# A change to a kernel

A Trainium2 kernel in raw Bass. Each change is traced through the code before it is run; then its result is given, and at the end why.

## The inputs

From the reference program:

~~~python
D_MODEL = 1024
BATCH = 1
SEQ = 1024
DEPTH = 1
D_MIX = D_MODEL
HEAD_DIM = 64
N_Q_HEADS = 8
N_KV_HEADS = 2
Q_PER_KV = N_Q_HEADS // N_KV_HEADS
D_ATTN = N_Q_HEADS * HEAD_DIM
D_CONV = D_MIX - D_ATTN
CONV_WIDTH = 31
WINDOW = 128
BLOCK = 128
N_BUCKETS = 32
MAX_EXACT = N_BUCKETS // 2
MAX_DISTANCE = 128
D_FF = int(math.ceil(8 * D_MODEL / 3 / 256) * 256)
EPS = 1e-6
D_Q = N_Q_HEADS * HEAD_DIM
D_KV = N_KV_HEADS * HEAD_DIM
D_IN = D_Q + 2 * D_KV + 2 * D_CONV
CHUNK = 64
Q_BLOCK = 128
MEM_LEN = 256
MLA_HEADS = 4
MLA_Q_RANK = 256
MLA_KV_RANK = 128
MLA_NOPE = 64
MLA_ROPE = 32
MLA_V = 128
ROPE_THETA = 10000.0
FOX_HEADS = 4
FOX_DIM = 64
CHK_HEADS = 4
CHK_DIM = 64
CHK_LEFT = 8
BAND = (CHK_LEFT + 1) * CHUNK
REL_MAX = 128
REL_SIZE = (CHUNK - 1) + REL_MAX + 1
A_WIDTH = MLA_HEADS * MLA_V
B_WIDTH = FOX_HEADS * FOX_DIM
C_WIDTH = CHK_HEADS * CHK_DIM
MIX_WIDTH = A_WIDTH + B_WIDTH + C_WIDTH
IN_WIDTH = sum(IN_SIZES)
CROSS_HEADS = 4
CROSS_DIM = 128
def setup_inputs(seed=0):
    out = dict(first_inputs(seed))
    for name, value in second_inputs(seed + 1).items():
        if name != "x":
            out[name + "_2"] = value
    return out
def setup_inputs(seed=0):
    import zlib
    import numpy as np
    out = dict(_drawn_inputs(seed))
    spreads = {}
    factors = {'attn_sinks': 8.0,
     'q_norm_2': 6.653,
     'norm_cross_2': 8.0,
     'norm_mem_2': 8.0,
     'norm_ffn_2': 2.757}
    for name, (base, spread) in spreads.items():
        noise = np.random.default_rng([zlib.crc32(name.encode()), seed]).standard_normal(out[name].shape)
        drawn = base * np.exp(spread * noise) if base else spread * noise
        out[name] = jnp.asarray(drawn.astype(out[name].dtype))
    for name, factor in factors.items():
        out[name] = (out[name] * factor).astype(out[name].dtype)
    return out
~~~

## The kernel

This version passes the check below. Parts that the changes do not touch are left out, as marked.

~~~python
import math
from contextlib import ExitStack
import numpy as np
import concourse.bass as bass
from concourse import mybir
F32 = mybir.dt.float32
F32R = mybir.dt.float32r
ACT = mybir.ActivationFunctionType
ALU = mybir.AluOpType
AX = mybir.AxisListType
S = 1024
D = 1024
NT = 8
# ... lines 14 to 19 left out
KB = 1024
RT = D ** -0.5
RING = 5
SCRATCH = 1024
class Signal:
    def __init__(self, port, sem, step=1):
        self.port, self.sem, self.step, self.n, self.at = port, sem, step, 0, {}
    def up(self, key):
        self.n += self.step
        self.at[key] = self.n
        if self.port is not None:
            self.port.newest = (self, key)
        return self.sem, self.step
# ... lines 33 to 41 left out
    def wait_ge(self, signal, key):
        if self.counting:
            return
        value = signal.at[key]
        if self.met.get(signal.sem.name, 0) < value:
            self.met[signal.sem.name] = value
            self.e.wait_ge(signal.sem, value)
# ... lines 49 to 54 left out
def constants():
    ident = np.eye(128, dtype=np.float32)
# ... lines 57 to 80 left out
def weight_chunks(I, t2):
    plan, first = [], {}
    def cols(w, c0, nk=8, n=128):
        src = w[:, c0:c0 + n].rearrange("(k p) c -> p k c", p=128)
        plan.append((nk * n, [(lambda s: s[:, 0:nk * n].rearrange("p (k c) -> p k c", k=nk), src)]))
    def rows(w, ks, ranges):
        width = sum(b - a for a, b in ranges)
# ... lines 88 to 113 left out
        first[name] = len(plan)
# ... lines 115 to 158 left out
        src = I["w_uq_2"][0][k * 128:(k + 1) * 128, :].rearrange("p (h c) -> p h c", h=4)
        for a, b, at in ((0, 96, 0), (80, 96, 96), (64, 80, 112)):
# ... lines 161 to 188 left out
def build(nc, ctx, I, out_dram):
    BASE = 16512
    off = {"stage": BASE, "wh": BASE + 8 * KB, "wl": BASE + (8 + 4 * RING) * KB}
# ... lines 192 to 197 left out
    def sb(name, shape, at, dt=F32):
        return nc.alloc_sbuf_tensor_at(name, shape, dt, offset=at)
    def big(name, shape, kb, dt=F32):
        return sb(name, shape, off["big"] + int(kb * KB), dt)
    P = ctx.enter_context(nc.psum_tensor("P", [128, 8, 512], F32))
    PF = P[:, :, :].rearrange("p b n -> p (b n)")
    stage = [sb(f"stage{i}", [128, 1024], off["stage"] + 4 * KB * i) for i in range(2)]
    WH = [sb(f"wh{i}", [128, 1024], off["wh"] + 4 * KB * i, F32R) for i in range(RING)]
    WL = [sb(f"wl{i}", [128, 1024], off["wl"] + 4 * KB * i, F32R) for i in range(RING)]
    WS = [sb(f"ws{i}", [128, 1024], off["wl"] + 4 * KB * i) for i in range(RING)]
    stage += [sb("stage2", [128, 1024], off["sg"]), big("stage3", [128, 1024], 72)]
    AH = sb("ah", [128, 8, 1024], off["ah"], F32R)
    AL = sb("al", [128, 8, 1024], off["al"], F32R)
    SG = [sb(f"sg{i}", [128, 512], off["sg"] + 2 * KB * i) for i in range(2)]
    at = off["small"]
# ... lines 213 to 217 left out
    ident, nhalf, epsc, sinks, nsink = (smalls[n] for n in ("ident", "nhalf", "epsc", "sinks", "nsink"))
    stats, causal, fbias = smalls["stats"], smalls["causal"], smalls["fbias"]
    ra = smalls["ra"][:, :].rearrange("p (a b) -> p a b", a=2)
    PE, AC, DV, PL = Port(), Port(), Port(), Port()
    SP = Port()
    engines = (PE, AC, DV, PL)
    def signal(port, name, step=1):
# ... lines 225 to 227 left out
    mm, tp, sc, pv = (signal(PE, "pe_" + n) for n in ("products", "transposes", "scores", "values"))
    wh, ah, cp, ex, sq, gl = (signal(AC, "act_" + n) for n in (
# ... lines 230 to 259 left out
    def col(at, n=1):
# ... lines 261 to 263 left out
    plan, first = weight_chunks(I, t2_dram)
# ... lines 265 to 309 left out
        for before in ring_before[user]:
# ... lines 311 to 333 left out
        before = slot_before[n]
# ... lines 335 to 342 left out
    def load_to(c):
        e = SP.e
        while loaded[0] < min(c + 1, len(plan)):
# ... lines 346 to 351 left out
            for dst, src in plan[n][1]:
                e.dma_start(dst(stage[place(n)]), src).then_inc(*l_stage[place(n)].up(n))
            loaded[0] += 1
    def send_to(c):
        e = AC.e
        while sent[0] < min(c + 1, len(plan)):
            n = sent[0]
            if in_sevens(n)[0] is None and in_downs(n)[0] is None:
                AC.wait_ge(l_stage[place(n)], n)
                ring_free(AC, (None, n))
                e.activation(WH[n % RING][:, 0:plan[n][0]], stage[place(n)][:, 0:plan[n][0]], ACT.Copy).then_inc(*wh.up(n))
# ... lines 363 to 392 left out
    def transposes(src, n, key, banks, ready):
        e = PE.e
        for g in range(0, n, 4):
            b, w = banks[g // 4], min(4, n - g)
            claim(b, al, (key, g))
            PE.wait_ge(l_const, "ident")
# ... lines 399 to 402 left out
    def transposed_hi(n, key, banks, t, k0, free=()):
        e = AC.e
        for g in range(0, n, 4):
# ... lines 406 to 409 left out
            e.activation(AH[:, k0 + g:k0 + g + w, 128 * t:128 * t + 128],
                         P[:, b, 0:128 * w].rearrange("p (k c) -> p k c", k=w), ACT.Copy).then_inc(*ah.up((key, g)))
    def transposed_lo(n, key, banks, t, k0):
        e = DV.e
        for g in range(0, n, 4):
            b, w = banks[g // 4], min(4, n - g)
            DV.wait_ge(ah, (key, g))
# ... lines 417 to 423 left out
    def columns_group(key, i, th, c, b, freed, rows, nk=8, last=1):
        claim(b, *freed)
        PE.wait_ge(*lows(c))
        wait_rows(PE, rows)
        W, w = WH[c % RING], WL[c % RING]
# ... lines 429 to 434 left out
    def columns_part(key, i, th, c, b, freed, rows, ks):
        if ks[0] == 0:
            claim(b, *freed)
            PE.wait_ge(*lows(c))
            wait_rows(PE, rows)
        W, w = WH[c % RING], WL[c % RING]
# ... lines 441 to 467 left out
    class Pass:
# ... lines 469 to 553 left out
        def freed(self, t):
# ... lines 555 to 595 left out
        kk, at = {"B11": (k, 0), "B21": (4 + k, 0), "B22": (4 + k, 512), "T1": (k, 512)}[op]
        return AH[:, kk, at:at + 512], AL[:, kk, at:at + 512]
    class PairedPass(Pass):
# ... lines 599 to 617 left out
        def bank(self, b):
# ... lines 619 to 635 left out
        def turn_act(self, u, banks):
            AC.wait_ge(mm, (self.name, 1, u))
            for i, op in enumerate(("B11", "B21")):
                AC.wait_ge(tp, ((self.name, u), 4 * i))
                AC.e.activation(self.whole(op, u), self.bank(banks[i]), ACT.Copy).then_inc(*cp.up((self.name, op, u)))
            for i, op in enumerate(("B11", "B21")):
                AC.wait_ge(cp, (self.name, op, u))
                AC.e.activation(self.part(op, u)[0], self.whole(op, u), ACT.Copy).then_inc(
                    *ah.up(((self.name, u), 4 * i)))
        def turn_dve(self, u, banks):
            for i, op in enumerate(("B11", "B21")):
                hi, lo = self.part(op, u)
                DV.wait_ge(ah, ((self.name, u), 4 * i))
                DV.e.tensor_tensor(lo, self.whole(op, u), hi.bitcast(F32), ALU.subtract).then_inc(
                    *al.up(((self.name, u), 4 * i)))
        def late_act(self, u):
            AC.wait_ge(tp, ((self.name, u + 4), 4))
            AC.wait_ge(mm, (self.name, 1, u + 4))
            AC.e.activation(self.part("B22", u)[0], self.bank(self.late_banks(u)[1]), ACT.Copy).then_inc(
                *ah.up((self.name, "B22", u)))
        def late_dve(self, u):
# ... lines 657 to 662 left out
            DV.wait_ge(ah, (self.name, "B22", u))
# ... lines 664 to 675 left out
        def upper_act(self, op, u):
# ... lines 677 to 681 left out
            AC.e.activation(self.part(op, u)[0], self.whole(op, u), ACT.Copy).then_inc(*ah.up((self.name, op, u)))
        def lower_dve(self, op, u):
            hi, lo = self.part(op, u)
            DV.wait_ge(ah, (self.name, op, u))
# ... lines 686 to 693 left out
    def rows_pe(ps, base, orders, slot, ready, last_turn=None):
# ... lines 695 to 783 left out
    def input_loads():
# ... lines 785 to 789 left out
        e.dma_start(ident[:, :], I["c_ident"]).then_inc(*l_const.up("ident"))
# ... lines 791 to 855 left out
    def u_units(c):
        base = first["u"] + 2 * c
        for th in range(2):
            for i in range(2):
                freed = (gl, ("u", c, th)) if i == 0 else (ev, ("u", c, th))
# ... lines 861 to 919 left out
    def one_tap(c, w, a, b):
        e = DV.e
        src, dst = hp[:, c, w + a:w + b], acc[:, c, a:b]
        key = (c, w) if b - a == 1024 else (c, w, a)
        if w == 0:
# ... lines 925 to 930 left out
            e.tensor_scalar(dst, src, cwt[:, c, 0:1], cwt[:, c, 31:32], ALU.mult, ALU.add).then_inc(*tap.up(key))
        else:
            DV.wait_ge(tap, last_tap[c])
            e.scalar_tensor_tensor(dst, src, cwt[:, c, w:w + 1], dst, ALU.mult, ALU.add).then_inc(*tap.up(key))
# ... lines 935 to 938 left out
    def mixer1_act():
# ... lines 940 to 986 left out
        for i, name in enumerate(KVQ):
# ... lines 988 to 991 left out
            if name == "q0":
                for g in range(2):
                    AC.wait_ge(tp, ("v1", g))
                    e.activation(v1[:, 4 * g:4 * g + 4, :], P[:, 2 + g, :].rearrange("p (t d) -> p t d", t=4),
                                 ACT.Copy).then_inc(*cp.up(("v1", g)))
# ... lines 997 to 1063 left out
    memx = [sb(f"memx{i}", [128, 1024], off["ah"] + (24 + 4 * i) * KB) for i in range(2)]
# ... lines 1065 to 1095 left out
        at = 128 + 48 * (n % 3)
        return [col(at + 8 * i, 8) for i in range(6)]
    def conv_cols(tb):
        at = 280 + 10 * (tb % 4)
# ... lines 1100 to 1113 left out
    def swa_pe():
        e = PE.e
        def scores(i):
            n, g = swa[i]
            W, b = swa_width(i), i % 2
# ... lines 1119 to 1127 left out
        def turns(i):
            W, b = swa_width(i), 3 + i % 2
            nb = W // 128
            claim(b, *((ev if swa_on_dve(i) else cp), ("swa_pt", i)))
            PE.wait_ge(ex, ("swa", i))
# ... lines 1133 to 1137 left out
        def values(i):
# ... lines 1139 to 1151 left out
            ins.then_inc(*pv.up(("swa", i)))
# ... lines 1153 to 1168 left out
        def mem_key(m):
# ... lines 1170 to 1173 left out
            W, w = WH[c % RING], WL[c % RING]
# ... lines 1175 to 1216 left out
    def swa_act():
        e = AC.e
        def turned(i):
            if not swa_on_dve(i):
                AC.wait_ge(tp, ("swa", i))
                if i >= 2:
                    AC.wait_ge(pv, ("swa", i - 2))
                out, in_ = swa_pt_view(i)
                e.activation(out, in_, ACT.Copy).then_inc(*cp.up(("swa_pt", i)))
        def exps(i):
            n, g = swa[i]
            W, s = swa_width(i), s1[i % 3]
# ... lines 1229 to 1233 left out
            ins.then_inc(*ex.up(("swa", i)))
            if g == 3:
                AC.wait_ge(sm, ("swa_es", n))
                e.activation(esum, es, ACT.Exp).then_inc(*ex.up(("swa_es", n)))
        for i in range(N1 + 3):
# ... lines 1239 to 1246 left out
            for tb in conv_step(i):
                AC.wait_ge(tp, ("yc", tb))
                e.activation(yc1[tb][:, :], P[:, SWA_BANK["yc", tb], :], ACT.Copy).then_inc(*cp.up(("yc", tb)))
# ... lines 1250 to 1256 left out
            if 8 <= i <= 11:
# ... lines 1258 to 1260 left out
                e.activation(MH[:, 4 * g:4 * g + 4, 128 * k:128 * k + 128],
                             P[:, SWA_BANK["mem", k, g], :].rearrange("p (k c) -> p k c", k=4), ACT.Copy).then_inc(*ah.up(("mem", k, g)))
            if 13 <= i <= 16:
                m = i - 13
                AC.wait_ge(mm, ("xk", m))
                e.activation(xk_out[:, m, :], P[:, SWA_BANK["xk", m], 0:256], ACT.Copy).then_inc(*cp.up(("xk", m)))
            if i in (18, 20):
                t = (i - 18) // 2
                AC.wait_ge(mm, ("xv", t))
                e.activation(xv_out[:, t, :], P[:, SWA_BANK["xv", t], :], ACT.Copy).then_inc(*cp.up(("xv", t)))
# ... lines 1271 to 1274 left out
    def swa_dve():
        e = DV.e
        def turned(i):
            if swa_on_dve(i):
                DV.wait_ge(tp, ("swa", i))
                DV.wait_ge(pv, ("swa", i - 2))
                out, in_ = swa_pt_view(i)
                e.tensor_copy(out, in_).then_inc(*ev.up(("swa_pt", i)))
        def outputs(n):
            rsum, esum = swa_rows(n)[0:2]
            den, rden = swa_rows(n)[4:6]
            DV.wait_ge(ex, ("swa", 4 * n + 3))
            DV.wait_ge(ex, ("swa_es", n))
# ... lines 1288 to 1291 left out
            DV.wait_ge(pv, ("swa", 4 * n + 3))
# ... lines 1293 to 1297 left out
        def maxima(i):
            n, g = swa[i]
            W, b, s = swa_width(i), i % 2, s1[i % 3]
# ... lines 1301 to 1331 left out
        for i in range(N1 + 3):
# ... lines 1333 to 1336 left out
            if 9 <= i <= 12:
                k, g = (i - 9) // 2, (i - 9) % 2
                DV.wait_ge(ah, ("mem", k, g))
# ... lines 1340 to 1390 left out
    def z_act(th, c):
# ... lines 1392 to 1400 left out
        AC.e.activation(ZH[:, c, cs], ZS[c][:, :], ACT.Copy).then_inc(*ah.up(("z", th, c)))
    def z_dve(th, c):
        cs = slice(512 * th, 512 * th + 512)
        DV.wait_ge(ah, ("z", th, c))
# ... lines 1405 to 1433 left out
    def pw_act():
        e = AC.e
        for th in range(2):
            for m in range(4):
                AC.wait_ge(mm, ("pw", th, m))
                AC.wait_ge(l_kv, "all")
                e.activation(AH[:, 4 + m, 512 * th:512 * th + 512], P[:, PW_BANKS[th][m], :], ACT.Copy).then_inc(
# ... lines 1441 to 1448 left out
    def pw_dve():
        e = DV.e
        for th in range(2):
            for m in range(4):
                cs = slice(512 * th, 512 * th + 512)
                DV.wait_ge(ah, ("pw", th, m))
# ... lines 1455 to 1465 left out
    def stored(port, name):
        for i in range(2):
            port.wait_ge(l_h[i], (name, (2 if name == "ffn1" else 6) + i))
# ... lines 1469 to 1485 left out
    class DownPass(Pass):
# ... lines 1487 to 1517 left out
        def square(self, t, key, cs, s):
            self.junk_free(AC, t)
            AC.e.activation(self.xn_of(t)[:, cs], CR[t][:, cs], ACT.Square, scale=RT, accum_out=s).then_inc(
                *sq.up((self.name, key, t)))
# ... lines 1522 to 1730 left out
    ES = {u: sb(f"es{i}", [128, 512], off["extra"] + 2 * KB * i) for i, u in enumerate(EARLY_SUMS)}
    ES[2, "S2"] = ES[0, "S2"]
    class Ffn:
# ... lines 1734 to 1794 left out
        def freed(self, m, op):
# ... lines 1796 to 1873 left out
        def upper(self, u):
# ... lines 1875 to 1883 left out
            AC.e.activation(hi, src, ACT.Copy).then_inc(*wh.up((self.name, (m, op))))
# ... lines 1885 to 1887 left out
        def copy(self, m):
# ... lines 1889 to 1893 left out
            AC.e.activation(self.block(m, "C22" if m >= 2 else "C12"), P[:, self.banks(m)[0], :], ACT.Copy).then_inc(
                *cp.up((self.name, m, "A11")))
        def copy_last(self, m):
            AC.wait_ge(mm, (self.name, (m, "S4")))
            AC.e.activation(SB[:, 2 + m, :], P[:, self.banks(m)[3], :], ACT.Copy).then_inc(*cp.up((self.name, m, "S4")))
        def silu(self, m, b):
            dst = self.block(m, b)
# ... lines 1901 to 1908 left out
            AC.e.activation(dst, src, ACT.Silu).then_inc(*gl.up((self.name, m, b)))
# ... lines 1910 to 1916 left out
        def act(self):
# ... lines 1918 to 1966 left out
            for u in range(4, len(DOWN) - 1):
# ... lines 1968 to 1970 left out
                if u == DOWN_AT["S1", HF - 1] + LEAD:
                    for key, op, at in (("P1", "A11", 0), ("P5", "S1", 512)):
                        for j in range(4):
                            AC.wait_ge(mm, (self.name, op, j))
                            AC.e.activation(CR[j if op == "A11" else 4 + j][:, at:at + 512],
                                            P[:, self.down_bank(op, j), :], ACT.Copy).then_inc(
# ... lines 1977 to 2013 left out
        def down_upper(self, u):
# ... lines 2015 to 2022 left out
            AC.e.activation(self.rows_place(u)[0], RF[b][:, :], ACT.Copy).then_inc(*ah.up((self.name, "split", u)))
# ... lines 2024 to 2031 left out
            AC.e.activation(self.weight_place(u)[0], self.weight_whole(u), ACT.Copy).then_inc(
# ... lines 2033 to 2062 left out
        def sums(self, m, op):
# ... lines 2064 to 2066 left out
            def times(b, src):
# ... lines 2068 to 2073 left out
                dst = self.block(m, b)
                e.tensor_tensor(dst, x if src is None else src, self.block(m - 1, b), ALU.mult).then_inc(
# ... lines 2076 to 2202 left out
        def down_lower(self, u):
            self.weight_sum(u + 1)
            hi, lo = self.rows_place(u)
            DV.wait_ge(ah, (self.name, "split", u))
# ... lines 2207 to 2212 left out
        def down_dve(self):
# ... lines 2214 to 2220 left out
            def bank(op, j):
# ... lines 2222 to 2369 left out
    ffn1 = Ffn("ffn1", out_pass, ffn1_pass)
    ffn2 = Ffn("ffn2", co_pass, final_pass)
    def head_rows(i):
        at = 326 + 8 * (i % 4)
        return col(at, 4), col(at + 4, 4)
    def head_cols(x):
        at = 358 + 2 * (x % 4)
# ... lines 2377 to 2380 left out
    def turn_bank(key):
        turn_at[key] = 4 + turn_n[0] % 2
        turn_n[0] += 1
# ... lines 2384 to 2389 stand in the diff
        def pt(self, x, g, w):
            return self.turned[x % 2][:, g:g + w, :]
        def at(self, x):
            return x // 4, x % 4
        def view(self, x):
            a, b = self.width(x // 4)
            W, p = b - a, self.pairs[x % len(self.pairs)][0]
            if self.kind == "chunk" and W > 512:
                return W, W // 2, P[:, p:p + 2, 0:W // 2]
# ... lines 2399 to 2404 stand in the diff
            for it in range(self.n + 3):
                if it < self.n:
                    i, h = self.at(it)
                    (W, size, _), a, p = self.view(it), self.width(i)[0], self.pairs[it % len(self.pairs)]
                    claim(p[0], freed, (self.kind, it))
                    if W > 512:
                        claim(p[1], freed, (self.kind, it))
                    self.inputs_ready(PE, it)
                    for w in range(0, W, size):
                        n = min(size, W - w)
                        keys = self.k(h, a + w, a + w + n)
                        for y, part in enumerate(keys):
# ... lines 2417 to 2424 stand in the diff
                        claim(b, ev if self.turns_by_dve(x, g) else cp, (self.kind, "pt", x, g))
# ... lines 2426 to 2435 stand in the diff
                        claim(b, ev, (self.kind, "o", i))
                    for g in range(0, nb, 4):
                        PE.wait_ge(ev if self.turns_by_dve(x, g) else cp, (self.kind, "pt", x, g))
                    for kb in range(nb):
                        ins = e.matmul(P[:, b, self.dv * h:self.dv * h + self.dv], self.pt(x, kb, 1)[:, 0, :],
                                       self.v(h, k0 + kb), start=kb == 0, stop=kb == nb - 1)
                    ins.then_inc(*pv.up((self.kind, x)))
# ... lines 2443 to 2451 left out
        def before_last_turn(self):
            pass
        def filling_act(self, it):
            pass
        def copy_turned(self, port, x):
            nb = self.view(x)[0] // 128
            for g in range(0, nb, 4):
                if (port is DV) != bool(self.turns_by_dve(x, g)):
                    continue
                w = min(4, nb - g)
                port.wait_ge(tp, (self.kind, x, g))
                if x >= 2:
                    port.wait_ge(pv, (self.kind, x - 2))
                dst = self.pt(x, g, w)
                src = P[:, turn_at[(self.kind, x, g)], 0:128 * w].rearrange("p (k c) -> p k c", c=128)
                if port is DV:
                    port.e.tensor_copy(dst, src).then_inc(*ev.up((self.kind, "pt", x, g)))
                else:
                    port.e.activation(dst, src, ACT.Copy).then_inc(*cp.up((self.kind, "pt", x, g)))
        def last_turn(self, x):
            return tp, (self.kind, x, 4 * ((self.view(x)[0] // 128 - 1) // 4))
        def act(self):
            e = AC.e
# ... lines 2475 to 2493 stand in the diff
            for it in range(self.n + 3, self.n + 6):
                self.later_act(it)
            AC.ends(self.kind)
        def square(self, i):
            s, n = group_cols(i)[0], self.nh * self.dv
            AC.wait_ge(ev, (self.kind, "o", i))
            if i >= 2:
                AC.wait_ge(rs, (self.kind, i - 2))
            AC.e.activation(self.junk(i), self.outs[i % len(self.outs)][:, :], ACT.Square, scale=n ** -0.5,
                            accum_out=s).then_inc(*sq.up((self.kind, i)))
        def dve(self):
# ... lines 2505 to 2522 stand in the diff
                                    rden.unsqueeze(2).to_broadcast([128, self.nh, self.dv]),
                                    ALU.mult).then_inc(*ev.up((self.kind, "o", i)))
# ... lines 2525 to 2530 left out
        def turned_dve(self, it):
            pass
# ... lines 2533 to 2535 left out
        def maximum(self, x):
            W, _, src = self.view(x)
            DV.wait_ge(sc, (self.kind, x))
            self.mask(x, W, src)
# ... lines 2540 to 2547 stand in the diff
            DV.e.tensor_scalar(nm, m, -1.0, None, ALU.mult).then_inc(*sm.up((self.kind, "nm", x)))
# ... lines 2549 to 2555 left out
        def scaled(self, i, dst, g):
            DV.wait_ge(rs, (self.kind, i))
            DV.wait_ge(l_gout, "all")
            DV.e.scalar_tensor_tensor(dst, self.outs[i % len(self.outs)][:, :], group_cols(i)[2], g, ALU.mult,
                                      ALU.mult).then_inc(*xn.up((self.kind, i)))
    cv = big("cv", [128, 8, 256], 0)
# ... lines 2562 to 2565 left out
    b2 = big("b2", [128, 4, 640], 40)
    yc = big("yc", [128, 8, 256], 62.5)
    gout = sb("gout", [128, 1024], off["sg"])
    fqs = big("fqs", [128, 4, 1024], 70.5, F32R)
    fk1 = big("fk1", [128, 4, 1024], 16, F32R)
    fk2 = [sb(f"fk2_{i}", [128, 1024], off["extra"] + 4 * KB * i, F32R) for i in range(3)] + [big("fk2_3", [128, 1024], 4, F32R)]
    fb = sb("fb", [128, 4, 1024], off["al"])
    CH = big("ch", [128, 3, 1024], 32, F32R)
    CL = big("cl", [128, 3, 1024], 44, F32R)
    kpe = big("kpe", [128, 1024], 0)
# ... lines 2576 to 2583 stand in the diff
            for p in range(8):
                c, ii = base + p // per, p % per
                PE.wait_ge(*lows(c))
                ins = mm3(P[:, b, 0:width], AH[:, p, 128 * t:128 * t + 128], AL[:, p, 128 * t:128 * t + 128],
                          WH[c % RING][:, width * ii:width * ii + width], WL[c % RING][:, width * ii:width * ii + width],
                          p == 0, p == 7)
            ins.then_inc(*mm.up((key, t)))
            if between:
# ... lines 2592 to 2599 stand in the diff
        after(SP, "cq")
        stored(SP, "ffn1")
# ... lines 2602 to 2604 left out
        skewed_load(b2, sk2, 4, 768, 640, l_b2)
        load_to(first["fv"] + 2)
    def chunk_in_pe():
        for th in (1, 0):
            for i, (key, m) in enumerate(CHUNK_BANKS):
                columns_group(key, m, th, first["chunk"] + i, chunk_bank(key, m, th), (al, (key, m, th)),
                              rows_of("ffn1", th), last=0)
                if th:
                    for t in ffn1_pass.turns_behind[i]:
# ... lines 2614 to 2620 stand in the diff
        c = first["chunk"]
        def queries(m, th):
            AC.wait_ge(mm, ("cq", m, th))
            after(AC, "ffn1")
            for s_ in range(2):
                ins = e.activation(cqs[64 * s_:64 * s_ + 64, 2 * m + s_, 512 * th:512 * th + 512],
                                   P[64 * s_:64 * s_ + 64, chunk_bank("cq", m, th), :], ACT.Copy, scale=0.125)
            ins.then_inc(*ah.up(("cq", m, th)))
        def keys(m, th):
            AC.wait_ge(mm, ("ck", m, th))
            after(AC, "cq")
            stored(AC, "ffn1")
            for s_ in range(2):
                for o_ in range(2):
                    ins = e.activation(ck1[64 * o_:64 * o_ + 64, 2 * m + s_, 512 * th:512 * th + 512],
                                       P[64 * s_:64 * s_ + 64, chunk_bank("ck", m, th), :], ACT.Copy)
            ins.then_inc(*ah.up(("ck", m, th)))
# ... lines 2638 to 2650 left out
        queries(1, 0)
        keys(0, 0)
# ... lines 2653 to 2661 stand in the diff
        def queries(m, th):
            DV.wait_ge(ah, ("cq", m, th))
            after(DV, "ffn1")
# ... lines 2665 to 2670 left out
        def keys(m, th):
            DV.wait_ge(ah, ("ck", m, th))
# ... lines 2673 to 2689 left out
        e.memset(b2[0:64, :, 576:640], NEG)
        e.memset(b2[64:128, :, 0:64], NEG).then_inc(*zf.up("b2"))
        DV.ends("chunk_in")
    def chunk_in_pool():
        low_to(first["chunk"] + 3)
        PL.ends("cq")
        low_to(first["chunk"] + 8)
# ... lines 2697 to 2703 stand in the diff
        def width(self, i):
            return max(0, 128 * i - 512), 128 * i + 128
        def q(self, h, i):
            return cqs[:, h, 128 * i:128 * i + 128]
        def k(self, h, a, b):
            return [ck1[:, h, a:b], ck2[:, h, a:b]]
# ... lines 2710 to 2717 stand in the diff
                for th in range(2):
                    port.wait_ge(al, ("cq", m, th))
                    port.wait_ge(al, ("ck", m, th))
        def began(self, port):
# ... lines 2722 to 2728 stand in the diff
            DV.wait_ge(zf, "b2")
            self.biased_maximum(x, src, dst, bias)
        def junk(self, i):
            return yc[:, i, :]
        def out_free(self, i):
# ... lines 2734 to 2745 stand in the diff
                if i < 2:
                    low_to(self.sends[3 + 3 * i])
                self.roots(i)
            PL.ends(self.kind)
    chunked = Chunked()
# ... lines 2751 to 2760 left out
        at = 378 + 6 * (t % 4)
# ... lines 2762 to 2769 left out
    def fox_queries_act(m, th):
        AC.wait_ge(mm, ("fq", m, th))
        for s_ in range(2):
            ins = AC.e.activation(fqs[64 * s_:64 * s_ + 64, 2 * m + s_, 512 * th:512 * th + 512],
                                  P[64 * s_:64 * s_ + 64, fqk_bank("fq", m, th), :], ACT.Copy, scale=0.125)
        ins.then_inc(*ah.up(("fq", m, th)))
    def fox_keys_act(m, th, s_):
        AC.wait_ge(mm, ("fk", m, th))
        for o_ in range(2):
            ins = AC.e.activation(fk1[64 * o_:64 * o_ + 64, 2 * m + s_, 512 * th:512 * th + 512],
                                  P[64 * s_:64 * s_ + 64, fqk_bank("fk", m, th), :], ACT.Copy)
        ins.then_inc(*ah.up(("fk", m, th, s_)))
    def fox_queries_dve(m, th):
        cs = slice(512 * th, 512 * th + 512)
        DV.wait_ge(ah, ("fq", m, th))
# ... lines 2785 to 2789 left out
    def fox_keys_dve(m, th, s_):
        cs = slice(512 * th, 512 * th + 512)
        DV.wait_ge(ah, ("fk", m, th, 1))
# ... lines 2793 to 2797 left out
    def fox_later_pe(j, ks):
        name, m = FOX_LATER[j]
        columns_part(name, m, 1, fqk_piece(name, m), fqk_bank(name, m, 1),
                     (al, (name, m, 1) if name == "fq" else (name, m, 1, 1)), rows_of("ffn1", 1), ks)
    def narrow_sp():
# ... lines 2803 to 2811 left out
        e.dma_start(f_dram, fl[:, :]).then_inc(*l_fb.up("rows"))
        load_to(first["uq"] + 1)
        SP.wait_ge(l_fb, "rows")
        for th in range(2):
# ... lines 2816 to 2818 left out
            for h in range(4):
                e.dma_start(fb[:, h, 512 * th:512 * th + 512],
# ... lines 2821 to 2859 left out
    def narrow_act():
        e = AC.e
        after(AC, "chunk")
        def turned(t):
            b, cs = narrow_turn_bank(t), slice(128 * t, 128 * t + 128)
            AC.wait_ge(tp, ("nar", t))
            e.activation(CH[:, :, cs], P[:, b, 0:384].rearrange("p (k c) -> p k c", k=3), ACT.Copy).then_inc(
                *ah.up(("nar", t)))
            e.activation(kpe[64:96, cs], P[64:96, b, 384:512], ACT.Copy)
            e.activation(fl[0:4, cs], P[0:4, b, 384:512], ACT.Copy).then_inc(*cp.up(("nar", t)))
# ... lines 2870 to 2882 left out
        e.activation(z1[:, :], z1[:, :], ACT.Exp, scale=-1.0).then_inc(*ex.up("z"))
        AC.wait_ge(ex, "z")
        e.activation(z1[:, :], z1[:, :], ACT.Ln, bias=1.0).then_inc(*ex.up("ln"))
        send_to(first["fqk"] + 2)
        for t in range(NT):
            AC.wait_ge(mm, ("fv", t))
            e.activation(fv[:, t, :], P[:, fv_bank(t), 0:256], ACT.Copy).then_inc(*cp.up(("fv", t)))
# ... lines 2890 to 2898 left out
    def narrow_dve():
# ... lines 2900 to 2904 left out
        def turned(t):
            b, cs = narrow_turn_bank(t), slice(128 * t, 128 * t + 128)
            DV.wait_ge(ah, ("nar", t))
# ... lines 2908 to 2939 left out
        DV.wait_ge(ex, "ln")
# ... lines 2941 to 2959 left out
        low_to(first["uq"])
        PL.ends("fqk")
# ... lines 2962 to 2967 stand in the diff
        squares = [big(f"sq3_{i}", [128, 256], 60 + i) for i in range(2)]
        sends = {1: first["uq"] + 1, 5: first["wo"], 12: first["wo"] + 1, 17: first["wo"] + 2}
        gain = (512, 768)
# ... lines 2971 to 2976 stand in the diff
            return fqs[:, h, 128 * i:128 * i + 128]
        def k(self, h, a, b):
            return [fk1[:, h, a:b], fk2[h][:, a:b]]
        def v(self, h, kb):
            return fv[:, kb, 64 * h:64 * h + 64]
# ... lines 2982 to 2990 left out
        def maximum(self, x):
            W, _, src = self.view(x)
            DV.wait_ge(l_nar, "all")
            DV.wait_ge(sc, (self.kind, x))
            DV.e.tensor_tensor(src[:, W - 128:W], src[:, W - 128:W], causal[:, :], ALU.add).then_inc(
# ... lines 2996 to 3002 stand in the diff
        def filling_pe(self, it):
            if it < 9:
                fox_later_pe(1 + it // 3, range(3 * (it % 3), min(8, 3 * (it % 3) + 3)))
        def filling_act(self, it):
            if it == 3:
                fox_queries_act(1, 1)
            if it in (6, 7, 9, 10):
                fox_keys_act(it // 3 - 2, 1, it % 3)
# ... lines 3011 to 3013 left out
            if it in (7, 8, 10, 11):
                fox_keys_dve((it - 1) // 3 - 2, 1, (it - 1) % 3)
# ... lines 3016 to 3025 stand in the diff
        def turn_args(self, who, i):
            n = who.nh * who.dv // 128
            if who is chunked:
                return n, ("chunk", i), (6 + i % 2,)
            return n, (self.kind, i), (6 + i % 2,)
        def later_pe(self, it):
            self.filling_pe(it)
            who, i = self.turn_key(it)
            if who:
                n, key, banks = self.turn_args(who, i)
                src = yc[:, i, :] if who is chunked else self.outs[i % 2]
                transposes(src, n, key, banks, (xn, (who.kind, i)))
        def later_act(self, it):
            who, i = self.turn_key(it)
            if who:
# ... lines 3041 to 3048 stand in the diff
            who, i = self.turn_key(it)
            if who:
                n, key, banks = self.turn_args(who, i)
                transposed_lo(n, key, banks, i, 6 if who is chunked else self.k0)
# ... lines 3053 to 3058 left out
    fox = Fox()
# ... lines 3060 to 3065 left out
    def mla_sp():
        SP.wait_ge(sc, ("fox", 4 * NT - 1))
# ... lines 3068 to 3109 left out
    def mla_copy_act(name, x, th):
        src = P[:, mla_bank(name, x, th), :]
        key, cs = ((name, x) if name == "mv" else (name, x, th)), slice(512 * th, 512 * th + 512)
        AC.wait_ge(mm, key)
        if name == "mq":
            ins = AC.e.activation(mq[0:64, x, cs], src[0:64, :], ACT.Copy, scale=MS)
        elif name == "mk":
            ins = AC.e.activation(mk[0:64, x, cs], src[0:64, :], ACT.Copy)
        else:
            ins = AC.e.activation(mv_[:, x, :], src, ACT.Copy)
        ins.then_inc(*cp.up(key))
    def mla_in_act():
        after(AC, "fox")
# ... lines 3123 to 3140 left out
    def mla_in_dve():
        after(DV, "fox")
# ... lines 3143 to 3157 left out
        PL.wait_ge(ro, (3, 0))
    class Latent(Fox):
# ... lines 3160 to 3165 stand in the diff
        sends = {13: first["wo"] + 3, 16: first["wo"] + 4}
        gain = (0, 512)
        k0 = 0
        def q(self, h, i):
            return mq[0:96, h, 128 * i:128 * i + 128]
        def k(self, h, a, b):
            return [mk[0:96, h, a:b]]
        def v(self, h, kb):
            return mv_[:, kb, 128 * h:128 * h + 128]
        def inputs_ready(self, port, it):
            if it < 4:
# ... lines 3177 to 3183 stand in the diff
                port.wait_ge(ev, ("mk_pe", 3, 1))
                port.wait_ge(cp, ("mk", 3, 1))
# ... lines 3186 to 3193 left out
        def filling_act(self, it):
            if 1 <= it <= len(MLA_LATER):
                name, x = MLA_LATER[it - 1]
                mla_copy_act(name, x, 1)
# ... lines 3198 to 3225 left out
        def mask(self, x, W, src):
            DV.e.memset(src[0:64, W - 64:W], NEG).then_inc(*zf.up(("mla", x)))
# ... lines 3228 to 3253 left out
    def xq_act():
        e = AC.e
        c = first["xq"]
        def queries(m, th):
            AC.wait_ge(mm, ("xq", m, th))
            after(AC, "wo")
            e.activation(xq[:, m, 512 * th:512 * th + 512], P[:, xq_bank(m, th), :], ACT.Copy,
# ... lines 3261 to 3280 left out
    def xq_pool():
        low_to(first["co"] + 1)
# ... lines 3283 to 3291 stand in the diff
        sends = {3: first["co"] + 2, 6: first["co"] + 3}
        def width(self, i):
# ... lines 3294 to 3298 left out
        def v(self, h, kb):
            return xv[:, kb, 128 * h:128 * h + 128]
# ... lines 3301 to 3308 left out
        def square(self, i):
            pass
        def mask(self, x, W, src):
            pass
# ... lines 3313 to 3322 left out
        def later_dve(self, it):
            pass
# ... lines 3325 to 3332 left out
    def tensor_program():
# ... lines 3334 to 3338 left out
        ffn1.pe()
        chunk_in_pe()
        chunked.pe()
        narrow_pe()
        fox.pe()
# ... lines 3344 to 3352 left out
    def scalar_program():
# ... lines 3354 to 3356 left out
        rows_act(out_pass, first["out"], 8, ffn1.first_units_act)
        ffn1.act()
        chunk_in_act()
        chunked.act()
        narrow_act()
        fox.act()
# ... lines 3363 to 3428 left out
    for port, program in programs:
# ... lines 3430 to 3476 left out
~~~

## The check

Each version is built for the chip and then run in the instruction-level simulator with its race detector on. The run must end, and the outputs must be finite and agree with the reference within bounds. A version can fail by a data race, a semaphore race, a deadlock, NaN or inf, wrong values, a read of memory that it has not written, or a refusal by the build. The simulator fills memory that was never written with NaN and refuses most reads of bytes that still belong to an earlier tile.

## Change 1, to the kernel above

~~~diff
--- before.py
+++ after.py
@@ -2384,6 +2384,7 @@
         return turn_at[key]
     class Heads:
         nh = 4
+        deep = 16
         pairs = ((0, 1), (2, 3))
         n = 4 * NT
         biased = False
@@ -2399,6 +2400,23 @@
             return W, 512, PF[:, 512 * p:512 * p + W]
         def turns_by_dve(self, x, g):
             return (x + g // 4) % 2
+        def lag(self, x):
+            return 3 if x < self.deep else 2
+        def turned_at(self, it):
+            return [x for x in (it - 3, it - 2) if 0 <= x < self.n and x + self.lag(x) == it]
+        def ended_at(self, it):
+            for x in self.turned_at(it - 1):
+                if self.at(x)[1] == self.nh - 1:
+                    return self.at(x)[0]
+            return None
+        def places(self, x):
+            return (x % 4,) if x < self.deep else (x % 3,)
+        def prob(self, x):
+            return self.probs[x % (4 if x < self.deep else 3)]
+        def prob_free(self, port, x):
+            earlier = [y for y in range(x) if set(self.places(y)) & set(self.places(x))]
+            if earlier:
+                port.wait_ge(*self.last_turn(earlier[-1]))
         def pe(self):
             e = PE.e
             freed = mx if self.biased else ex
@@ -2417,8 +2435,7 @@
                             ins = e.matmul(P[:, p[w // size], 0:n], self.q(h, i), part, start=y == 0,
                                            stop=y == len(keys) - 1)
                     ins.then_inc(*sc.up((self.kind, it)))
-                if 2 <= it <= self.n + 1:
-                    x = it - 2
+                for x in self.turned_at(it):
                     nb = self.view(x)[0] // 128
                     for g in range(0, nb, 4):
                         b, w = turn_bank((self.kind, x, g)), min(4, nb - g)
@@ -2426,10 +2443,9 @@
                         PE.wait_ge(ex, (self.kind, x))
                         for j in range(w):
                             ins = e.transpose(P[:, b, 128 * j:128 * j + 128],
-                                              self.probs[x % 3][:, 128 * (g + j):128 * (g + j) + 128], ident[:, :])
+                                              self.prob(x)[:, 128 * (g + j):128 * (g + j) + 128], ident[:, :])
                         ins.then_inc(*tp.up((self.kind, x, g)))
-                if it >= 3:
-                    x = it - 3
+                for x in self.turned_at(it - 1):
                     (i, h), nb = self.at(x), self.view(x)[0] // 128
                     b, k0 = 6 + i % 2, self.width(i)[0] // 128
                     if h == 0:
@@ -2475,19 +2491,18 @@
             self.began(AC)
             for it in range(self.n + 3):
                 self.filling_act(it)
-                if 2 <= it <= self.n + 1:
-                    self.copy_turned(AC, it - 2)
+                for x in self.turned_at(it):
+                    self.copy_turned(AC, x)
                 if it < self.n:
                     i, h = self.at(it)
                     W, _, src = self.view(it)
-                    dst = self.probs[it % 3][:, 0:W]
+                    dst = self.prob(it)[:, 0:W]
                     AC.wait_ge(sm, (self.kind, "nm", it))
-                    if it >= 3:
-                        AC.wait_ge(*self.last_turn(it - 3))
+                    self.prob_free(AC, it)
                     e.activation(dst, dst if self.biased else src, ACT.Exp, bias=head_cols(it)[0],
                                  accum_out=head_rows(i)[0][:, h:h + 1]).then_inc(*ex.up((self.kind, it)))
-                if it >= 3 and self.at(it - 3)[1] == self.nh - 1:
-                    self.square(self.at(it - 3)[0])
+                if self.ended_at(it) is not None:
+                    self.square(self.ended_at(it))
                 if it in self.sends:
                     send_to(self.sends[it])
                 self.later_act(it)
@@ -2505,18 +2520,18 @@
             e = DV.e
             self.began(DV)
             for it in range(self.n + 3):
-                if 2 <= it <= self.n + 1:
-                    self.copy_turned(DV, it - 2)
+                for x in self.turned_at(it):
+                    self.copy_turned(DV, x)
                 self.turned_dve(it - 1)
                 if it < self.n:
                     self.maximum(it)
-                if it >= 3 and self.at(it - 3)[1] == self.nh - 1:
-                    i = self.at(it - 3)[0]
+                i = self.ended_at(it)
+                if i is not None:
                     rsum, rden = head_rows(i)
-                    DV.wait_ge(ex, (self.kind, it - 3))
+                    DV.wait_ge(ex, (self.kind, self.nh * i + self.nh - 1))
                     e.reciprocal(rden, rsum).then_inc(*sm.up((self.kind, "rden", i)))
                     DV.wait_ge(sm, (self.kind, "rden", i))
-                    DV.wait_ge(pv, (self.kind, it - 3))
+                    DV.wait_ge(pv, (self.kind, self.nh * i + self.nh - 1))
                     self.out_free(i)
                     e.tensor_tensor(self.outs[i % len(self.outs)][:, :].rearrange("p (h d) -> p h d", h=self.nh),
                                     P[:, 6 + i % 2, 0:self.nh * self.dv].rearrange("p (h d) -> p h d", h=self.nh),
@@ -2540,8 +2555,7 @@
             DV.e.tensor_reduce(head_cols(x)[0], src, AX.X, ALU.max, negate=True).then_inc(*sm.up((self.kind, "nm", x)))
         def biased_maximum(self, x, src, dst, bias):
             nm, m = head_cols(x)
-            if x >= 3:
-                DV.wait_ge(*self.last_turn(x - 3))
+            self.prob_free(DV, x)
             DV.e.tensor_tensor_reduce(out=dst, in0=src, in1=bias, scale=1.0, scalar=NEG, op0=ALU.add, op1=ALU.max,
                                       accum_out=m).then_inc(*mx.up((self.kind, x)))
             DV.wait_ge(mx, (self.kind, x))
@@ -2576,8 +2590,8 @@
     CHUNK_BANKS = {("cq", 0): (1, 0), ("cq", 1): (2, 3), ("ck", 0): (4, 6), ("ck", 1): (5, 7)}
     def chunk_bank(key, m, th):
         return CHUNK_BANKS[key, m][th]
-    def token_group(key, base, per, width, bank, freed, rows, between=None):
-        for t in range(NT):
+    def token_group(key, base, per, width, bank, freed, rows, between=None, tiles=range(NT)):
+        for t in tiles:
             b = bank(t)
             claim(b, freed, (key, t))
             wait_rows(PE, [((rows, t), 0), ((rows, t), 4)])
@@ -2592,8 +2606,12 @@
                 between(t)
         for c in range(base, base + 8 // per):
             chunk_done[c] = (mm, (key, NT - 1))
+    CV_EARLY = 5
     def cv_bank(t):
-        return (6 + t) % 8
+        return (6, 7, 0, 1, 2, 3, 7, 1)[t]
+    def cv_copy_act(t):
+        AC.wait_ge(mm, ("cv", t))
+        AC.e.activation(cv[:, t, :], P[:, cv_bank(t), 0:256], ACT.Copy).then_inc(*cp.up(("cv", t)))
     def chunk_sp():
         e = SP.e
         load_to(first["cv"] + 1)
@@ -2614,7 +2632,7 @@
                         ffn1_pass.turn_pe(*ffn1_pass.last_turns[t])
             if th:
                 PE.ends("cq")
-        token_group("cv", first["cv"], 4, 256, cv_bank, cp, "ffn1")
+        token_group("cv", first["cv"], 4, 256, cv_bank, cp, "ffn1", tiles=range(CV_EARLY))
         PE.ends("chunk_in")
     def chunk_in_act():
         e = AC.e
@@ -2653,9 +2671,8 @@
         send_to(c + 6)
         keys(1, 0)
         send_to(c + 8)
-        for t in range(NT):
-            AC.wait_ge(mm, ("cv", t))
-            e.activation(cv[:, t, :], P[:, cv_bank(t), 0:256], ACT.Copy).then_inc(*cp.up(("cv", t)))
+        for t in range(CV_EARLY):
+            cv_copy_act(t)
         AC.ends("chunk_in")
     def chunk_in_dve():
         e = DV.e
@@ -2697,7 +2714,8 @@
         PL.ends("chunk_in")
     class Chunked(Heads):
         kind, dv, biased = "chunk", 64, True
-        probs = [big(f"s2_{i}", [128, 640], 50 + 2.5 * i) for i in range(3)]
+        probs = [big(f"s2_{i}", [128, 640], 50 + 2.5 * i) for i in range(3)] + [
+            sb("s2_3", [128, 512], off["extra"] + 12 * KB)]
         turned = [big(f"pt2_{i}", [128, 5, 128], 57.5 + 2.5 * i) for i in range(2)]
         outs = [big("o2", [128, 256], 86.5)]
         sends = {3: first["narrow"] + 3, 6: first["fv"]}
@@ -2710,8 +2728,8 @@
         def v(self, h, kb):
             return cv[:, kb, 64 * h:64 * h + 64]
         def inputs_ready(self, port, it):
-            if it == 3:
-                port.wait_ge(cp, ("cv", NT - 1))
+            if it in (4, 8):
+                port.wait_ge(cp, ("cv", CV_EARLY - 1 if it == 4 else NT - 1))
             if it:
                 return
             for m in range(2):
@@ -2722,7 +2740,7 @@
             after(port, "chunk_in")
         def maximum(self, x):
             W, _, src = self.view(x)
-            dst, bias = self.probs[x % 3][:, 0:W], b2[:, x % 4, 640 - W:640]
+            dst, bias = self.prob(x)[:, 0:W], b2[:, x % 4, 640 - W:640]
             if W > 512:
                 dst, bias = (v_.rearrange("p (a n) -> p a n", a=2) for v_ in (dst, bias))
             DV.wait_ge(sc, (self.kind, x))
@@ -2734,12 +2752,16 @@
             if i >= 1:
                 DV.wait_ge(xn, ("chunk", i - 1))
         def later_pe(self, it):
-            pass
+            if CV_EARLY + it < NT:
+                token_group("cv", first["cv"], 4, 256, cv_bank, cp, "ffn1", tiles=(CV_EARLY + it,))
+        def filling_act(self, it):
+            if CV_EARLY <= CV_EARLY + it - 1 < NT:
+                cv_copy_act(CV_EARLY + it - 1)
         def later_act(self, it):
             pass
         def later_dve(self, it):
-            if it >= 7 and it % 4 == 3:
-                i = (it - 7) // 4
+            i = self.ended_at(it - 1)
+            if i is not None:
                 self.scaled(i, yc[:, i, :], gout[:, 768:1024])
         def pool(self):
             for i in range(NT):
@@ -2962,6 +2984,7 @@
     class Fox(Heads):
         kind, dv, biased = "fox", 64, True
         probs = [sb(f"p3_{i}", [128, 1024], off["ah"] + 4 * KB * i) for i in range(3)]
+        narrow_probs = [sb(f"p3n_{i}", [128, 512], off["ah"] + kb * KB) for i, kb in enumerate((0, 4, 8, 2))]
         turned = [[sb(f"pt3_0{i}", [128, 4, 128], off["ah"] + 12 * KB + 2 * KB * i) for i in range(2)],
                   [sb("pt3_10", [128, 4, 128], off["extra"] + 12 * KB), big("pt3_11", [128, 4, 128], 56)]]
         outs = [big(f"o3_{i}", [128, 256], 58 + i) for i in range(2)]
@@ -2971,6 +2994,10 @@
         k0 = 4
         def pt(self, x, g, w):
             return self.turned[x % 2][g // 4][:, g % 4:g % 4 + w, :]
+        def places(self, x):
+            return (((0, 0),), ((1, 0),), ((2, 0),), ((0, 1),))[x % 4] if x < self.deep else ((x % 3, 0), (x % 3, 1))
+        def prob(self, x):
+            return self.narrow_probs[x % 4] if x < self.deep else self.probs[x % 3]
         def width(self, i):
             return 0, 128 * i + 128
         def q(self, h, i):
@@ -2996,7 +3023,7 @@
                 *ev.up((self.kind, "mask", x)))
             DV.wait_ge(ev, (self.kind, "mask", x))
             DV.wait_ge(l_fb, (1 if W > 512 else 0, 3))
-            self.biased_maximum(x, src, self.probs[x % 3][:, 0:W], fb[:, x % 4, 0:W])
+            self.biased_maximum(x, src, self.prob(x)[:, 0:W], fb[:, x % 4, 0:W])
         def before_last_turn(self):
             for h in range(3):
                 mla_queries_pe(h, 0)
@@ -3016,10 +3043,11 @@
         def junk(self, i):
             return self.squares[i % 2][:, :]
         def turn_key(self, it):
-            if it >= 9 and it % 4 == 1 and (it - 9) // 4 < NT:
-                return self, (it - 9) // 4
-            if self.kind == "fox" and (it == 0 or it > 0 and it % 4 == 3) and (it + 1) // 4 < NT:
-                return chunked, (it + 1) // 4
+            i = self.ended_at(it - 3)
+            if i is not None:
+                return self, i
+            if self.kind == "fox" and it % 4 == 0 and it // 4 < NT:
+                return chunked, it // 4
             return None, 0
         def turns_by_dve(self, x, g):
             return x >= 16 and (x + g // 4) % 2
@@ -3041,8 +3069,8 @@
                 n, key, banks = self.turn_args(who, i)
                 transposed_hi(n, key, banks, i, 6 if who is chunked else self.k0)
         def later_dve(self, it):
-            if it >= 7 and it % 4 == 3 and (it - 7) // 4 < NT:
-                i = (it - 7) // 4
+            i = self.ended_at(it - 1)
+            if i is not None:
                 self.scaled(i, self.outs[i % 2][:, :], gout[:, self.gain[0]:self.gain[1]])
         def turned_dve(self, it):
             self.filling_dve(it)
@@ -3160,6 +3188,7 @@
         kind, dv, biased = "mla", 128, False
         maximum, turns_by_dve, before_last_turn = Heads.maximum, Heads.turns_by_dve, Heads.before_last_turn
         probs = [sb(f"p4_{i}", [128, 1024], off["extra"] + 4 * KB * i) for i in range(3)]
+        narrow_probs = [sb(f"p4n_{i}", [128, 512], off["extra"] + kb * KB) for i, kb in enumerate((0, 4, 8, 2))]
         turned = [[big(f"pt4_{i}{g}", [128, 4, 128], (24, 32)[g] + 2 * i) for g in range(2)] for i in range(2)]
         outs = [sb("o4_0", [128, 512], off["extra"] + 12 * KB), sb("o4_1", [128, 512], off["sg"] + 2 * KB)]
         squares = [sb("sq4_0", [128, 512], off["al"] + 2 * KB), big("sq4_1", [128, 512], 52)]
@@ -3177,7 +3206,7 @@
                 port.wait_ge(ro, (it, 0))
                 port.wait_ge(ev, ("mk_pe", it, 0))
                 port.wait_ge(cp, ("mk", it, 0))
-            if it == 3:
+            if it == 4:
                 port.wait_ge(cp, ("mv", 3))
             if it == 16:
                 port.wait_ge(ro, (3, 1))
@@ -3283,9 +3312,10 @@
         PL.ends("xq")
     class Cross(Fox):
         kind, dv, biased = "cross", 128, False
+        deep = 0
         pairs = ((0,), (1,), (2,), (3,))
         pt, maximum, turns_by_dve, before_last_turn = Heads.pt, Heads.maximum, Heads.turns_by_dve, Heads.before_last_turn
-        filling_act = Heads.filling_act
+        filling_act, places, prob = Heads.filling_act, Heads.places, Heads.prob
         probs = [big(f"p5_{i}", [128, 256], i) for i in range(3)]
         turned = [big(f"pt5_{i}", [128, 2, 128], 3 + i) for i in range(2)]
         outs = [big(f"o5_{i}", [128, 512], 6 + 2 * i) for i in range(2)]
~~~

### Trace

1. Hunks, in diff order.
- Heads: new `deep = 16`, `lag`, `turned_at`, `ended_at`, `places`, `prob`, `prob_free`.
- PE loop: turns run over `turned_at(it)`, values over `turned_at(it - 1)`; turn banks 4/5 and value banks 6/7.
- ACT and DVE loops: copies, square and outputs follow the new lag; probability slots, the exp's included, come from `prob(x)`; waits on tp, pv, ex.
- `biased_maximum`: `prob_free(DV, x)` replaces the wait on x-3.
- cv: `token_group` gains `tiles`; banks become (6,7,0,1,2,3,7,1); tiles 5..7 move into Chunked `later_pe`, their copies into `filling_act`.
- Chunked: fourth slot `s2_3` at extra+12 KB; cv waits at it 4 and 8; `later_dve` uses `ended_at`.
- Fox: `narrow_probs` at ah+0, 4, 8, 2 KB; `places`, `prob`, `turn_key`, `later_dve`.
- Latent: `narrow_probs` at extra+0, 4, 8, 2 KB; the mv wait moves to it 4.
- Cross: `deep = 0`, with Heads `places` and `prob`.

2. Schedule by hand. x=0 turns at it 3 and its values come at it 4. x=15 turns at 18 and x=16 also at 18; their values are both at 19. x=17 turns at 19, x=31 at 33 with values at 34, the last trip of `range(self.n + 3)`. Each head appears exactly once.

3. Does the double turn at it=18 deadlock? The chunk turns are 15 g0, 16 g0, 16 g4 on alternating banks A, B, A. The second use of A needs the copy of 15, which waits `pv` 13, produced at it 17. The copies of 16 wait `pv` 14, issued on PE at it 18 after those turns, and nothing before it needs them. At it 19 the turn of 17 needs only the copies of 16; its own copy waits `pv` 15, issued at it 19. No cycle.

4. Are probability slots released properly? For chunk, x=4 waits turn 0, x=15 waits turn 11, x=16 (slot 1) waits turn 13, x=17 waits 14, x=18 waits 12, x=19 waits 16. For Fox, x=18 takes both halves of place 0, and `earlier[-1]` is 15, whose turn follows 12 on PE. PE completes matmuls in program order by the Trainium skill's TensorE page, so 15 covers 12. Slot-to-slot reuse closes. `s2_3` holds 512 columns and x=15 has W=512, so it fits.

5. Are `head_cols` (mod 4) still safe? For x<16 the DVE wait on the turn of x-4 implies `ex` x-4. In the unbiased classes the claim of the score bank requires `ex` x-2. Closed.

6. cv tiles. Tile 5 is issued at it 0 on bank 3, tile 6 at it 1 on bank 7, tile 7 at it 2 on bank 1. Scores with W≤512 use banks 0 and 2, so 1 and 3 stay idle until x=16. Bank 7 is next used by values of i=1 at it 8, through `claim`. ACT copies 5, 6, 7 at its 1, 2, 3, each after the PE trip that makes it. Values first use tile 0 at it 4, after the wait for tile 4; tile 5 is used much later than the it 8 wait. `chunk_done` names ("cv", 7), so the ring waits for the last tile, which PE issues at it 2, before ACT's send at it 3. Nothing fails here on the printed lines.

7. Output turns on banks 6/7. Fox own turns fall at its 10, 14, 18, 22, 25, 29, 33, 37; chunk turns at 0, 4, ..., 28. They never coincide. Bank 6: values i=0 at 4..7, chunk turn 2 at 8, Fox turn 0 at 10, values i=2 from 12; later Fox turn 2 at 18 and values i=4 from 19. Bank 7: values i=3 end at 19, chunk turn 5 at 20, Fox turn 3 at 22, values i=5 from 23. Each claim waits on something already issued. The final 37 lies in `range(self.n + 3, self.n + 6)`.

8. New memory: who else owns `narrow_probs[3]` of Fox? It is [128, 512] F32 at ah+2 KB, bytes 2048..4095. `AH = sb("ah", [128, 8, 1024], off["ah"], F32R)` puts k=0 at bytes 0..4095, so this slot is exactly `AH[:, 0, 512:1024]`, the k=0 rows for tokens 512..1023.

9. Is that half still being read during Fox? `filling_pe` runs for `it < 9`: `fox_later_pe(1 + it // 3, range(3 * (it % 3), ...))`, which calls `columns_part(name, m, 1, ..., rows_of("ffn1", 1), ks)`. This is the th=1 product over the ffn1 rows. Trips 0, 3 and 6 have ks = 0, 1, 2, so k=0 of tokens 512..1023 is read at its 0, 3 and 6. The body of `columns_part` is left out, but the th=1 argument, the th=1 rows wait and outputs landing at `512 * th` fix the operand. The old slots avoided this: for x≤8, W is at most 384, or 1536 bytes, inside the first 2 KB of each 4 KB row; `pt3_00` at ah+12 KB likewise uses only the lower half.

10. When does the new slot get written? x=3: `prob(3)` is `narrow_probs[3]`, W=128, bytes 2048..2559, tokens 512..639. In `maximum(3)` DVE waits `l_nar`, `sc` 3, its mask and `l_fb`; `prob_free(DV, 3)` finds no earlier place and waits for nothing. PE issues scores(3) and, through `later_pe`, `fox_later_pe(2, range(0, 3))` in that trip. The wait on `sc` 3 does not cover that product. `tensor_tensor_reduce` and then exp write bytes a PE matmul reads with no order between them.

11. Does anything else close it? The mm waits of `fox_queries_act(1, 1)` at it 3 concern j=1, finished at it 2, and sit on ACT. Keys at it 6 and later come too late. In addition the it=6 read, after the turn of x=3, sees probabilities in place of the rows, so the later keys would be wrong as well. x=7 at it 7 writes there again.

12. Latent's slot at extra+2 KB lies inside its own old slot 0 of 4 KB, used after Fox ends; no similar reader is printed. Cross keeps lag 2 and mod 3.

13. Forecast: the lag, banks and waits hold. The Fox slot at ah+2 KB overlaps live input rows, first as an unordered DVE write against a PE read at it 3. Wrong values are the consequence, but the race detector should report the race first.

Verdict before the run: it fails with a data race (chance of passing: 4 in 100).

### Result

The version read memory that it had not written, or went out of bounds.

~~~text
RuntimeError: Attempt to read data for sbuf tensor ah_68 (id: 25) accessed memory that's potentially conflicting with
  - p3n_3_240 (line 199, 
~~~

## Trying a fix

Steps 8 to 11 found it: `p3n_3` is `narrow_probs[3]`, whose write for x=3 lands on `ah` bytes that the product at it 6 still reads. The message is cut after "line 199". Only x=3 precedes that read, so only it needs another place.

~~~diff
--- before.py
+++ after.py
@@ -2998,4 +2998,6 @@
             return (((0, 0),), ((1, 0),), ((2, 0),), ((0, 1),))[x % 4] if x < self.deep else ((x % 3, 0), (x % 3, 1))
         def prob(self, x):
+            if x == 3:
+                return self.narrow_probs[0][:, 384:512]
             return self.narrow_probs[x % 4] if x < self.deep else self.probs[x % 3]
         def width(self, i):
~~~

x=3 has W=128 and fits columns 384 to 511 of slot 0; x=0, 4 and 8 end at 128, 256 and 384, and x=12 waits for turn 8, behind turn 3 on PE. x=7 waits for `sc` 7, issued after the last k=0 read at it 6. Latent inherits the same safe arithmetic. The remaining risk is a left-out reader of the upper half in Fox or at extra+2 KB in Latent. Chance of passing: 77 in 100.

The patched version passed the check.

The run confirms that moving x=3 clears the refusal; the patched version was not run on a chip. It cures the fault and keeps the lag, the four slots and the waits. `places(3)` still answers `((0, 1),)`, so x=7 waits for turn 3 without sharing bytes, and the bytes that x=3 shares with x=12 are covered by that earlier wait and by the order of the turns on PE, not by `places`. `places` is worth mending there. The override in Latent was not tested alone.

## Why change 1 failed

The deciding rule is the stated check: most reads of bytes that belong to another tile are refused, this matmul's read of its input rows among them. At it 6 PE first does `PE.wait_ge(ex, (self.kind, x))` for x=3, then runs `later_pe`, so that read follows the overwrite on every schedule. The call of `later_pe` in `Heads.pe` is left out, but the printed lines of the trip up to the values do not hold it, so it comes after the turn. The it 3 read is unordered with the same write, and the message does not say which of the two stopped the run.

Before the change, the width protected the rows: heads up to x=15 filled at most 512 columns, the lower half of a 4 KB slot. The upper half was first touched at x=16, after `filling_pe` had ended.

A chip would be harmed: the it 6 matmul would take probabilities as input rows and give wrong keys.

The trace in hindsight. Steps 8 to 11 reached the cause; step 13 and the verdict named the wrong kind of failure. It ranked "an unordered DVE write against a PE read at it 3" first and assumed, unchecked, that the race detector reports before the memory check.

Step 11 already held the certain event, "the it=6 read, after the turn of x=3", but called it only wrong values. The turn waits on `ex`, which makes that read ordered and so no race. The it 3 pair is unordered on every schedule, but which of the two comes first depends on how fast PE goes on after `sc` 3. The read at it 6 does not depend on that: it comes after the write on every schedule, and belonged in the forecast too.

The unordered pair at it 3 is a real second hazard. The patched version lacks it too, since x=3 now writes columns 384 to 511, outside the th=1 rows.

Step 11's claim that j=1 is what `fox_queries_act(1, 1)` waits for rests on `FOX_LATER`, which is not printed. The printed calls alone make the it 3 read overlap. The recounted turns, banks and lags in steps 2 to 7 agree with the code, with one slip. Step 5 says that in the unbiased classes the claim of the score bank requires `ex` x-2. That holds for Latent, but Cross has four single-bank `pairs`, so its claim requires only `ex` x-4. This is still enough for `head_cols`, which repeats every four heads.

To carry over. When a new buffer is laid over part of a live tensor, list every later read of that byte range under the old name. A read ordered after the new write is no race, but it takes the new buffer's bytes on every schedule, so forecast the checker's refusal, which meets most such reads. A read that is unordered with the write is a race as well.
